# A change to a kernel

A Trainium2 kernel in Tile. Each change is traced through the code before it is run; then its result is given, and at the end why.

## The inputs

From the reference program:

~~~python
D_MODEL = 1024
BATCH = 1
SEQ = 1024
DEPTH = 1
CHUNK = 64
Q_BLOCK = 128
HEAD_DIM = 64
N_RET_HEADS = 8
N_FOX_HEADS = 8
RET_WIDTH = N_RET_HEADS * HEAD_DIM
FOX_WIDTH = N_FOX_HEADS * HEAD_DIM
MIX_WIDTH = RET_WIDTH + FOX_WIDTH
N_MEM = 256
N_XATTN_HEADS = 4
XATTN_HEAD_DIM = D_MODEL // N_XATTN_HEADS
D_FF = -(-8 * D_MODEL // (3 * 256)) * 256
ROPE_BASE = 10000.0
EPS = 1e-6
NEG_INF = -1e30
IN_SIZES = (RET_WIDTH, RET_WIDTH, RET_WIDTH, RET_WIDTH, FOX_WIDTH, FOX_WIDTH, FOX_WIDTH, N_FOX_HEADS)
IN_WIDTH = sum(IN_SIZES)
kernel_name = "hymba_retention_fox_hybrid_block"
_drawn_inputs = setup_inputs
def setup_inputs(seed: int = 0) -> dict:
    key = jax.random.key(seed)
    ks = jax.random.split(key, 24)
    f32 = jnp.float32
    D = D_MODEL
    def w(k, shape, fan_in):
        return jax.random.normal(k, shape, f32) * fan_in ** -0.5
    def gain(k, shape):
        return 1.0 + 0.02 * jax.random.normal(k, shape, f32)
    return {
        "x": jax.random.normal(ks[0], (BATCH, SEQ, D), f32),
        "mem": jax.random.normal(ks[1], (BATCH, N_MEM, D), f32),
        "g_mix": gain(ks[2], (DEPTH, D)),
        "w_in": w(ks[3], (DEPTH, D, IN_WIDTH), D),
        "b_forget": jax.random.uniform(ks[4], (DEPTH, N_FOX_HEADS), f32, 1.0, 4.0),
        "g_ret_out": gain(ks[5], (DEPTH, N_RET_HEADS, HEAD_DIM)),
        "g_fox_q": gain(ks[6], (DEPTH, HEAD_DIM)),
        "g_fox_k": gain(ks[7], (DEPTH, HEAD_DIM)),
        "w_out": w(ks[8], (DEPTH, MIX_WIDTH, D), MIX_WIDTH),
        "g_xattn": gain(ks[9], (DEPTH, D)),
        "w_xq": w(ks[10], (DEPTH, D, D), D),
        "w_xkv": w(ks[11], (DEPTH, D, 2 * D), D),
        "g_mem": gain(ks[12], (DEPTH, D)),
        "g_xq": gain(ks[13], (DEPTH, XATTN_HEAD_DIM)),
        "g_xk": gain(ks[14], (DEPTH, XATTN_HEAD_DIM)),
        "w_xo": w(ks[15], (DEPTH, D, D), D),
        "g_ffn": gain(ks[16], (DEPTH, D)),
        "w_gate": w(ks[17], (DEPTH, D, D_FF), D),
        "w_up": w(ks[18], (DEPTH, D, D_FF), D),
        "w_down": w(ks[19], (DEPTH, D_FF, D), D_FF),
    }
def setup_inputs(seed=0):
    import zlib
    import numpy as np
    out = dict(_drawn_inputs(seed))
    spreads = {}
    factors = {'g_mix': 2.878,
     'g_ret_out': 6.616,
     'g_fox_q': 8.0,
     'g_fox_k': 8.0,
     'g_xattn': 8.0,
     'g_mem': 8.0,
     'g_xq': 8.0,
     'g_xk': 8.0,
     'g_ffn': 11.866}
    for name, (base, spread) in spreads.items():
        noise = np.random.default_rng([zlib.crc32(name.encode()), seed]).standard_normal(out[name].shape)
        drawn = base * np.exp(spread * noise) if base else spread * noise
        out[name] = __import__('jax').numpy.asarray(drawn.astype(out[name].dtype))
    for name, factor in factors.items():
        out[name] = (out[name] * factor).astype(out[name].dtype)
    return out
~~~

## The kernel

This version passes the check below. Parts that the changes do not touch are left out, as marked.

~~~python
import math
from contextlib import ExitStack
import numpy as np
import concourse.bacc as bacc
import concourse.bass as bass
import concourse.tile as tile
from concourse import mybir
from concourse.bass_utils import run_bass_kernel_spmd
F32 = mybir.dt.float32
F32R = mybir.dt.float32r
AF = mybir.ActivationFunctionType
ALU = mybir.AluOpType
AX = mybir.AxisListType
PSUM = bass.MemoryType.PSUM
DRAM = bass.MemoryType.DRAM
P = 128
D = 1024
T = 1024
NT = T // P
KC = D // P
HD = 64
NP_ = 4
RW = 512
M = 256
NX = 4
XD = 256
FF = 2816
NF_ = FF // P
# ... lines 29 to 58 left out
NS = 3
NTP = 2
# ... lines 61 to 74 left out
P_TP = 200
# ... lines 76 to 81 left out
class Driver:
# ... lines 83 to 87 left out
    def spawn(self, gen, delay=0.0):
        self.threads.append([self.now + delay, None, gen])
# ... lines 90 to 101 left out
    def _ready(self, th):
        return th[0] <= self.now and (th[1] is None or th[1]())
    def run(self, main):
        line = [self.now, None, main]
        while line is not None or self.threads:
            th = next((t for t in self.threads if self._ready(t)), None)
            if th is not None:
                if not self._step(th):
                    self.threads.remove(th)
            elif line is not None and self._ready(line):
                if not self._step(line):
                    line = None
            else:
                self.now += 100.0
                if self.now > 5e6:
                    raise AssertionError("the chains wait for each other")
    def take(self, tag, n, hold):
        sl = self.slots.setdefault(tag, [0.0] * n)
        yield lambda: min(sl) <= self.now
        sl[sl.index(min(sl))] = self.now + hold * HOLD
def trace(tc, a, out):
    nc = tc.nc
    ctx = ExitStack()
    drv = Driver()
    def pool(name, bufs=1, side="left", space=None, stack=None):
        kw = dict(name=name, bufs=bufs)
        if space is not None:
            kw["space"] = space
        else:
            kw["side"] = side
        if space != DRAM:
            kw["reuse_waits"] = "tile"
        cm = tc.tile_pool(**kw)
        return (stack or ctx).enter_context(cm)
    mm, act, dve, pol, sp = nc.tensor, nc.scalar, nc.vector, nc.gpsimd, nc.sync
    prio = lambda n: tc.high_priority(offset=n)
    f32 = lambda t: t.bitcast(F32)
    TR = 109.0
    flip = lambda o, x: mm.transpose(o, x, ident)
    act.preload_act_table_set("natural_log_exp_and_others")
    NG = NT // 2
    dram = pool("scratch", space=DRAM)
# ... lines 144 to 149 stand in the diff
    sm = pool("small", 2)
    ps = pool("ps", 1, space=PSUM)
    ps_mm = lambda: ps.tile([P, 512], F32, name="ps_mm", tag="mm", bufs=2)
    ps_s = lambda: ps.tile([P, 512], F32, name="ps_s", tag="s", bufs=NS)
    ps_tp = lambda: ps.tile([P, 4, P], F32, name="ps_tp", tag="tp", bufs=NTP)
# ... lines 155 to 167 stand in the diff
        cvn[0] += 1
        return [bt(i + n, shape, name) for n, name in enumerate(names)]
    wcount = [-1]
    def split_w(raw, shape):
        n = wcount[0] % 8 if wcount[0] >= 0 else 7
        if n < 3:
            hi, lo = (bt(W_AT[n] + i, shape, name) for i, name in enumerate(("w_hi", "w_lo")))
        else:
            hi = wA.tile(shape, F32R, name="w_hi", tag="whi")
            lo = wA.tile(shape, F32R, name="w_lo", tag="wlo")
        if wcount[0] >= 0:
            wcount[0] += 1
        with prio(P_W):
            act.copy(hi, raw)
            dve.tensor_tensor(lo, raw, f32(hi), ALU.subtract)
        return hi, lo
    def fetch_rows(src, k2, width, segs):
        raw = raws.tile([P, 2, 520 if width > 512 else 512], F32, name="raw", tag="raw")
        v = src[k2 * 2 * P:(k2 + 1) * 2 * P, :].rearrange("(k p) c -> p k c", p=P)
        off = 0
        for c0, m, pitch, n in segs:
            if m == 1:
                sp.dma_start(raw[:, :, off:off + n], v[:, :, c0:c0 + n])
            else:
                s0 = c0 % pitch
                for k in range(2):
                    pieces = v[:, k, c0 - s0:c0 - s0 + m * pitch].rearrange("p (s c) -> p s c", s=m)[:, :, s0:s0 + n]
                    sp.dma_start(raw[:, k, off:off + m * n].rearrange("p (s c) -> p s c", s=m), pieces)
            off += m * n
        return raw[:, :, :width]
    def load_rows(src, k2, width, segs):
        return split_w(fetch_rows(src, k2, width, segs), [P, 2, width])
    def load_cols(src, c):
        return [load_rows(src[:, c * 512:(c + 1) * 512], k2, 512, [(0, 1, 0, 512)]) for k2 in range(KC // 2)]
    def load_full(src):
        return [load_cols(src, c) for c in range(2)]
    def prod3(o, xh, xl, wh, wl, first, last):
        mm.matmul(o, xh, wh, start=first, stop=False)
        mm.matmul(o, xh, wl, start=False, stop=False)
        mm.matmul(o, xl, wh, start=False, stop=last)
    def gemm(o, x, w, c0, c1):
        xh, xl = x
        for k in range(KC):
            wh, wl = w[k // 2]
            prod3(o, xh[:, k, :], xl[:, k, :], wh[:, k % 2, c0:c1], wl[:, k % 2, c0:c1], k == 0, k == KC - 1)
            yield 3 * (max(c1 - c0, 256) / 2.4 + 2.5), 0.0
    def rstd(ss, n, inv):
# ... lines 215 to 218 left out
        dve.tensor_scalar(ms, ss, inv, EPS, ALU.mult, ALU.add)
        act.activation(t, ms, AF.Ln)
        act.activation(y, t, AF.Exp, scale=-0.5)
        dve.tensor_tensor(t, ms, y, ALU.mult)
        dve.scalar_tensor_tensor(t, t, -0.5, y, ALU.mult, ALU.mult)
        dve.scalar_tensor_tensor(r, t, 1.5, y, ALU.add, ALU.mult)
        return r
    def transpose_split(src, n, hi, lo):
        for b in range(0, n, 4):
            yield from take_tp(1800)
            tp = ps_tp()
            for j in range(4):
                flip(tp[:, j, :], src[:, (b + j) * P:(b + j + 1) * P])
            with prio(P_TP):
                act.copy(hi[:, b:b + 4, :], tp)
                dve.tensor_tensor(lo[:, b:b + 4, :], tp, f32(hi[:, b:b + 4, :]), ALU.subtract)
            yield 4 * TR, 0.0
    def norm(xt, gbc, xs):
        ss = sm.tile([P, 1], F32, name="ss", tag="ss1")
        act.activation(xs, xt, AF.Square, accum_out=ss)
        r = rstd(ss, 1, 1.0 / D)
        dve.scalar_tensor_tensor(xs, xt, r, gbc, ALU.mult, ALU.mult)
    def bcast(dst, src):
        sp.dma_start(dst, src.unsqueeze(0).to_broadcast([P, D]))
# ... lines 243 to 246 left out
    def chunk_segs(c):
        kind, p = order[c]
        first, n = (0, 4) if kind == "r" else (4, 3)
        segs = [(first * RW + p * P, n, RW, P)]
        if c == 0:
            segs.append((7 * RW, 1, 0, 8))
        width = n * P + (8 if c == 0 else 0)
        return width, segs
    def load_chunk(c):
        if c < len(order):
            weights[c] = [load_rows(a["w_in"], k2, *chunk_segs(c)) for k2 in range(KC // 2)]
    FX = ExitStack()
    foxp = pool("fox", 1, side="right", stack=FX)
    RT = ExitStack()
    retp = pool("ret", 1, side="right", stack=RT)
    xts, hnT = {}, {}
    def x_load(t):
        xts[t] = foxp.tile([P, T], F32, name="xt", tag="s_sb", bufs=4)
        sp.dma_start(xts[t], a["x"][t * P:(t + 1) * P, :])
    def x_scale(t):
        xs = foxp.tile([P, 2, T], F32, name="xs", tag=("kst", "vst")[t % 2], bufs=1)[:, 0, :]
        norm(xts.pop(t), gmix, xs)
        return xs
    def x_parts(t, xs):
# ... lines 271 to 277 stand in the diff
    gg = foxp.tile([P, 2, T], F32, name="gg", tag="fb", bufs=1)
    gmix, grow = gg[:, 0, :], gg[0:1, 1, :]
    sp.dma_start(grow, a["g_mix"].unsqueeze(0))
    sp.dma_start(tri, a["c_tri"])
    ones = tri[0:1, :]
    x_load(0)
    sp.dma_start(ident, a["c_ident"])
    x_load(1)
    first_raw = [fetch_rows(a["w_in"], k2, *chunk_segs(0)) for k2 in range(3)]
    x_load(2)
    dmask = retp.tile([P, 8, P], F32, name="dmask")
    gqt = retp.tile([P, NP_, P], F32, name="gqt")
    kdec = retp.tile([P, 8], F32, name="kdec")
    cdec = retp.tile([P, NP_], F32, name="cdec")
    cs = retp.tile([P, NT, 2, HD // 2], F32, name="cs")
# ... lines 293 to 296 left out
    ff = retp.tile([P, NT, 8], F32, name="ff")
    def load_tables():
        sp.dma_start(cs, a["c_cs"])
        sp.dma_start(gqt, a["c_gq"])
        sp.dma_start(dmask, a["c_dmask"])
        sp.dma_start(kdec, a["c_kdec"])
        sp.dma_start(cdec, a["c_cdec"])
        sp.dma_start(gret, a["g_ret_out"].rearrange("(c h) d -> (h d) c", h=2))
        for half in range(2):
            sp.dma_start(gqk[half * HD:(half + 1) * HD, 0:1], a["g_fox_q"].unsqueeze(1))
            sp.dma_start(gqk[half * HD:(half + 1) * HD, 1:2], a["g_fox_k"].unsqueeze(1))
        dve.tensor_scalar(gqk[:, 0:1], gqk[:, 0:1], -(HD ** -0.5), None, ALU.mult)
        sp.dma_start(bf, a["b_forget"].unsqueeze(0).to_broadcast([P, 8]))
# ... lines 310 to 314 left out
    def ret_gate(p, g, ro, rg):
        n, nh = RG, 2 * RG
        r3 = lambda x: x.rearrange("p t (h d) -> p (t h) d", d=HD)
        fl = lambda x: x.rearrange("p t c -> p (t c)")
        with prio(P_GATE):
            mu = sm.tile([P, nh], F32, name="mu", tag="mu")
            vs = sm.tile([P, nh], F32, name="vs", tag="vs")
            dve.tensor_reduce(mu, r3(ro), AX.X, ALU.add)
            dve.tensor_scalar(mu, mu, 1.0 / HD, None, ALU.mult)
            pol.tensor_tensor(r3(ro), r3(ro), mu.unsqueeze(2).to_broadcast([P, nh, HD]), ALU.subtract)
            sq = retp.tile([P, n, P], F32, name="sq", tag="sq", bufs=1)
            act.activation(fl(sq), fl(ro), AF.Square)
            dve.tensor_reduce(vs, r3(sq), AX.X, ALU.add)
            r = rstd(vs, nh, 1.0 / HD)
            act.activation(fl(sq), fl(rg), AF.Exp, scale=-1.0)
            act.activation(fl(sq), fl(sq), AF.Ln, bias=1.0)
            act.activation(fl(sq), fl(sq), AF.Exp, scale=-1.0)
# ... lines 332 to 336 left out
        tp = ps_tp()
# ... lines 338 to 345 left out
    def ret_tile(p, t, v, rot, ro, prev):
        yield lambda: prev[0] == t
        yield from take_tp(1200)
        tp = ps_tp()
# ... lines 350 to 352 left out
        kT = retp.tile([P, P], F32, name="kT", tag="kT", bufs=2)
# ... lines 354 to 370 left out
        if t < NT - 1:
            yield from take_s(1100)
            kv = ps_s()
# ... lines 374 to 393 left out
    def start(w):
# ... lines 395 to 398 left out
        shape = [P, 2, first_raw[0].shape[2]]
# ... lines 400 to 406 left out
        xs = x_scale(2)
        w.append(split_w(first_raw[3], shape))
        os = [[ps_mm(), ps_mm()], [ps_s(), ps_s()]]
        for k in range(KC):
            wh, wl = w[k // 2]
            for t in range(2):
                xh, xl = hnT[t]
                for n, o in enumerate(os[t]):
                    cols = slice(n * 260, (n + 1) * 260)
# ... lines 416 to 419 left out
    def x_next(t):
        if t + 1 < NT:
            x_load(t + 1)
        xs = x_scale(t)
# ... lines 424 to 512 left out
    def fox_group(p, g, h, qa, qb, kst, vst, fb):
# ... lines 514 to 557 left out
        def transposes(jb):
            yield from take_tp(1500)
            tp = ps_tp()
# ... lines 561 to 572 left out
        def products():
            jb, ph, pl, nu, at = blocks.pop(0)
            yield lambda: drv.now >= at
            for j, u0, cols in ((jb, 0, slice(0, 256)), (jb + 1, 2, slice(0, 256) if nu == 4 else slice(P, 256))):
                u1 = min(u0 + 2, nu)
                last = j == nj - 1
# ... lines 579 to 588 left out
        mine, other = slice(h * HD, (h + 1) * HD), slice((1 - h) * HD, (2 - h) * HD)
# ... lines 590 to 598 left out
    def fox_main(c, p):
# ... lines 600 to 619 left out
        def prep(g, dups):
# ... lines 621 to 623 left out
            for i in range(2):
                t = 2 * g + i
                yield from take_tp(2200)
                tp = ps_tp()
                for j in range(3):
                    flip(tp[:, j, :], dups[i][:, 2 * j:2 * j + 2, :].rearrange("p b d -> p (b d)"))
                cols = slice(t * P, (t + 1) * P)
                act.activation(qa[:, i], tp[:, 0:2, :], AF.Identity, scale=gqk[:, 0:1])
                for h in range(2):
                    r = slice(h * HD, (h + 1) * HD)
                    act.activation(kst[:HD, h, cols], tp[r, 2, :], AF.Identity, scale=gqk[r, 1:2])
                dve.scalar_tensor_tensor(qb[:, i], tp[:, 0:2, :], gqk[:, 0:1], f32(qa[:, i]), ALU.mult, ALU.subtract)
                for h in range(2):
                    r = slice(h * HD, (h + 1) * HD)
                    dve.scalar_tensor_tensor(kst[HD:, h, cols], tp[r, 2, :], gqk[r, 1:2], f32(kst[:HD, h, cols]), ALU.mult, ALU.subtract)
                yield 3 * TR, 0.0
            yield 0.0, 1600.0 + SLACK
            parts[g] = (qa, qb)
        drv.spawn(worker(0))
        drv.spawn(worker(1))
        for g in range(NG):
            fqk = foxp.tile([P, 2, 256], F32, name="fqk", tag="fqk", bufs=1)
            for i in range(2):
                t = 2 * g + i
                o = ps_mm()
                yield from gemm(o[:, :384], hnT[t], w, 0, 384)
                with prio(P_EV):
                    act.copy(fqk[:, i, :], o[:, 0:256])
                    for h in range(2):
# ... lines 653 to 655 left out
                        act.copy(vh, vo)
                        dve.tensor_tensor(vl, vo, f32(vh), ALU.subtract)
                if c == len(order) - 1:
                    hn_free[0] = t + 1
            if g == 0:
                load_chunk(c + 1)
            with prio(P_FQK):
                ss = sm.tile([P, 8], F32, name="ss8", tag="ss8")
                dups = [foxp.tile([P, 6, HD], F32, name="dup", tag="dup", bufs=2) for _ in range(2)]
                for i in range(2):
                    sq = dups[i][:, :4, :]
                    act.activation(sq.rearrange("p a d -> p (a d)"), fqk[:, i, :], AF.Square)
                    dve.tensor_reduce(ss[:, 4 * i:4 * i + 4], sq, AX.X, ALU.add)
                r = rstd(ss, 8, 1.0 / HD)
                for i in range(2):
                    x = fqk[:, i, :].rearrange("p (a d) -> p a d", d=HD)
                    q, k = r[:, 4 * i:4 * i + 2], r[:, 4 * i + 2:4 * i + 4]
                    pol.tensor_tensor(dups[i][:, :4, :].rearrange("p (a b) d -> p a b d", b=2), x[:, :2].unsqueeze(2).to_broadcast([P, 2, 2, HD]),
# ... lines 674 to 680 stand in the diff
    xs_tile = lambda name: st["mx"].tile([P, D], F32, name=name, tag="xs", bufs=1)
    def conv(src, t):
        ot = raws.tile([P, KC, P], F32, name="of", tag="raw")
        sp.dma_start(ot, src[t // 2][:, :, (t % 2) * P:(t % 2 + 1) * P].rearrange("k p t -> p k t"))
        hi, lo = conv_pair([P, KC, P], ("cv_hi", "cv_lo"))
        act.copy(hi, ot)
        dve.tensor_tensor(lo, ot, f32(hi), ALU.subtract)
        return hi, lo, drv.now + CONVT
    def bring(src, done, need, nxt, past, room=lambda t: True):
        for t in range(NT):
            yield lambda: done[t // 2] == need and past[0] >= t - 2 and room(t)
            nxt[t] = conv(src, t)
    def out_proj(nxt, past, w, before, after, tail):
        h = st["h"]
        steps = [(0, 0), (1, 0), (0, 1), (1, 1)] + [(t, c) for t in range(2, NT - 2) for c in range(2)]
        steps += [(NT - 2, 0), (NT - 1, 0), (NT - 2, 1), (NT - 1, 1)]
        for t, c in steps:
            if c == 0:
                before(t)
            yield lambda: t in nxt and drv.now >= nxt[t][2]
            o = ps_mm()
            yield from gemm(o, nxt[t][:2], w[c], 0, 512)
            cols = slice(c * 512, (c + 1) * 512)
            dve.tensor_tensor(h[t][:, cols], o, h[t][:, cols], ALU.add)
            if c == 1:
                past[0] = t + 1
                after(t)
            if (t, c) == (NT - 1, 0):
                tail()
    w_xkv = {0: []}
    def kv_ahead():
        yield lambda: hn_free[0] > 0
        wcount[0] = 0
        for n in range(4):
            yield lambda: hn_free[0] > min(n, 2)
            w_xkv[0].append(load_rows(a["w_xkv"][:, :512], n, 512, [(0, 1, 0, 512)]))
            yield 0.0, 800.0
# ... lines 718 to 724 stand in the diff
        sp.dma_start(gx[:, :, 1], a["g_xk"].rearrange("(c p) -> p c", p=P))
        dve.tensor_scalar(gx[:, :, 0], gx[:, :, 0], XD ** -0.5, None, ALU.mult)
        for t in range(2):
            mt = raws.tile([P, D], F32, name="mt", tag="raw")
            sp.dma_start(mt, a["mem"][t * P:(t + 1) * P, :])
            hi, lo = (bt(8 + 2 * t + i, [P, KC, P], name) for i, name in enumerate(("mem_hi", "mem_lo")))
            ms = xs_tile("ms")
            norm(mt, gmem, ms)
            yield 0.0, 4000.0
            yield from transpose_split(ms, KC, hi, lo)
            memT.append((hi, lo))
    memT = []
# ... lines 737 to 750 stand in the diff
            yield from take_tp(2500)
            tp = ps_tp()
            for h_ in range(2):
                for half in range(2):
                    flip(tp[:, half * 2 + h_, :], kn[:, h_, half * P:(half + 1) * P])
            for half in range(2):
                src = tp[:, half * 2:half * 2 + 2, :]
                dh = kT_hi[:, 2 * c:2 * c + 2, half, t * P:(t + 1) * P]
                dl = kT_lo[:, 2 * c:2 * c + 2, half, t * P:(t + 1) * P]
                act.activation(dh, src, AF.Identity, scale=gx[:, half, 1:2])
                dve.scalar_tensor_tensor(dl, src, gx[:, half, 1:2], f32(dh), ALU.mult, ALU.subtract)
            knl[0] += 1
            yield 4 * TR, 0.0
        yield lambda: len(w_xkv[0]) == 4
        kv_past = [0]
        nxt, past = st["nxt_o"] = {}, [0]
        drv.spawn(bring(o_dram, o_done, 3 * NP_, nxt, past, lambda t: knl[0] == 4 and kv_past[0] >= min(t, 2)))
        for c in range(4):
            w = w_xkv.pop(c)
            for t in range(2):
                yield lambda: len(memT) > t
                o = ps_mm()
                yield from gemm(o, memT[t], w, 0, 512)
                if t == 0:
                    if c < 3:
                        w_xkv[c + 1] = load_cols(a["w_xkv"], c + 1)
                    else:
                        st["w_out"] = load_full(a["w_out"])
                if c >= 2:
                    vh = v_hi[:, t, (c - 2) * 512:(c - 1) * 512]
                    act.copy(vh, o)
                    dve.tensor_tensor(v_lo[:, t, (c - 2) * 512:(c - 1) * 512], o, f32(vh), ALU.subtract)
                else:
# ... lines 784 to 786 left out
                    act.copy(kn.rearrange("p a b -> p (a b)"), o)
                    act.activation(kq, kn, AF.Square)
                    dve.tensor_reduce(ss, kq, AX.X, ALU.add)
                    r = rstd(ss, 2, 1.0 / XD)
                    dve.tensor_tensor(kn, kn, r.unsqueeze(2).to_broadcast([P, 2, XD]), ALU.mult)
                    drv.spawn(k_heads(c, t, kn))
                if c == 3:
                    kv_past[0] = t + 1
    def wout_main():
        yield lambda: "h" in st
        gxa = gbc("gxa")
        bcast(gxa, a["g_xattn"])
        h = st["h"]
        hn = st["hn"] = {}
        def x_norm(t):
            yield lambda: t == 0 or t - 1 in xn_past
            hi, lo = conv_pair([P, KC, P], ("cv_hi", "cv_lo"))
            xs = xs_tile("xs")
# ... lines 805 to 820 left out
    def xattn_main():
        w = st.pop("w_xq")
        hn = st["hn"]
        kT_hi, kT_lo = st["kT"]
        v_hi, v_lo = st["v"]
# ... lines 826 to 828 left out
        def q_heads(t, qn):
# ... lines 830 to 834 left out
            for half in range(2):
                yield from take_tp(1900)
                tp = ps_tp()
# ... lines 838 to 844 left out
        def attend():
            for g in range(NG):
                for x2 in range(2):
# ... lines 848 to 850 left out
                    for i in range(2):
# ... lines 852 to 863 left out
                        mx = sm.tile([P, 2], F32, name="mx", tag="mx")
# ... lines 865 to 874 left out
                    for i in range(2):
                        pt, at = pts[i]
                        yield lambda: drv.now >= at
                        yield from take_tp(1800)
                        tp = ps_tp()
# ... lines 880 to 882 left out
                        cols = slice(i * P, (i + 1) * P)
                        t4 = tp.rearrange("p (y m) t -> p y m t", y=2)
                        act.copy(ph[:, :, :, cols], t4)
                        dve.tensor_tensor(pl[:, :, :, cols], t4, f32(ph[:, :, :, cols]), ALU.subtract)
                        yield 4 * TR, 0.0
                    yield 0.0, 2000.0
                    for y in range(2):
                        x = 2 * x2 + y
                        yield from drv.take("pv", 1, 3200)
                        pv = ps_pv()
                        for half in range(2):
                            c = x * XD + half * P
                            o = pv[:, half * 256:(half + 1) * 256]
                            for mc in range(2):
                                wh, wl = v_hi[:, mc, c:c + P], v_lo[:, mc, c:c + P]
                                mm.matmul(o, wh, ph[:, y, mc, :], start=mc == 0, stop=False)
                                mm.matmul(o, wh, pl[:, y, mc, :], start=False, stop=False)
                                mm.matmul(o, wl, ph[:, y, mc, :], start=False, stop=mc == 1)
                            yield 6 * TR, 0.0
                        ot = xap.tile([P, 2, 256], F32, name="x_ot", tag="x_ot", bufs=2)
                        act.copy(ot.rearrange("p a b -> p (a b)"), pv)
                        sp.dma_start(o2_dram[g][2 * x:2 * x + 2].rearrange("k p t -> p k t"), ot)
                        o2_done[g] += 1
        drv.spawn(attend())
        xq_past = [0]
        nxt, past = st["nxt_o2"] = {}, [0]
        for t in range(NT):
            if t == NT - 2:
                drv.spawn(bring(o2_dram, o2_done, NX, nxt, past, lambda t: xq_past[0] >= min(NT - 2 + t, NT)))
            yield lambda: t in hn
            x = hn.pop(t)
            qn = raws.tile([P, NX, XD], F32, name="qn", tag="raw")
            qsq = xap.tile([P, XD], F32, name="qsq", tag="qsq", bufs=1)
            ss = sm.tile([P, 4], F32, name="ss4", tag="ss4")
            for c in range(2):
                o = ps_mm()
                yield from gemm(o, x, w[c], 0, 512)
                act.copy(qn[:, 2 * c:2 * c + 2, :].rearrange("p a b -> p (a b)"), o)
                for y in range(2):
                    act.activation(qsq, o[:, y * XD:(y + 1) * XD], AF.Square, accum_out=ss[:, 2 * c + y:2 * c + y + 1])
            with prio(P_XA):
                r = rstd(ss, 4, 1.0 / XD)
                dve.tensor_tensor(qn, qn, r.unsqueeze(2).to_broadcast([P, NX, XD]), ALU.mult)
            drv.spawn(q_heads(t, qn))
            xq_past[0] = t + 1
            if t + 3 < NT:
                drv.spawn(st["x_norm"](t + 3))
            if t == NT - 2:
                st["w_xo"] = load_full(a["w_xo"])
    def xo_main():
        w = st.pop("w_xo")
        h = st["h"]
        gff = gbc("gff")
        bcast(gff, a["g_ffn"])
        f_done = st["f_done"] = [0]
        def f_norm(t):
# ... lines 939 to 1029 stand in the diff
            if c == 0:
                drv.spawn(forget_cumsum())
            if c == len(order) - 2:
                drv.slow = SLOW2
                drv.spawn(kv_ahead())
                drv.spawn(mem_ahead())
                drv.spawn(fox_end())
    def whole():
        yield from mixing()
        yield from kv_main()
        drv.slow = SLOW3
# ... lines 1041 to 1047 stand in the diff
NAMES = ["x", "mem", "g_mix", "w_in", "b_forget", "g_ret_out", "g_fox_q", "g_fox_k", "w_out", "g_xattn", "w_xq",
         "w_xkv", "g_mem", "g_xq", "g_xk", "w_xo", "g_ffn", "w_gate", "w_up", "w_down"]
def build(shapes):
    nc = bacc.Bacc("TRN2", target_bir_lowering=False, num_devices=1)
    a = {n: nc.dram_tensor(n, list(s), F32, kind="ExternalInput").ap() for n, s in shapes.items()}
    out = nc.dram_tensor("out", [T, D], F32, kind="ExternalOutput").ap()
    with tile.TileContext(nc) as tc:
        trace(tc, a, out)
    return nc
def arrays(inputs):
    m = {n: np.ascontiguousarray(np.asarray(inputs[n])[0]) for n in NAMES}
    m.update(shape_constants())
    return m
def kernel(**inputs):
    m = arrays(inputs)
    nc = build({n: v.shape for n, v in m.items()})
    r = run_bass_kernel_spmd(nc, [m], core_ids=[0])
    return r.results[0]["out"].reshape(1, T, D)
~~~

## The check

Each version is built for the chip and then run in the instruction-level simulator with its race detector on. The run must end, and the outputs must be finite and agree with the reference within bounds. A version can fail by a data race, a semaphore race, a deadlock, NaN or inf, wrong values, a read of memory that it has not written, or a refusal by the build. The simulator fills memory that was never written with NaN and refuses most reads of bytes that still belong to an earlier tile. Tile gives a tile its slot at its first write; tiles of one tag take their slots in the order in which the code first writes them, while other ready work may be reordered; a deadlock over slots is found when the kernel is built. The race detector takes semaphore waits and drains, with what follows from them, as order. Queue order serves between TensorE's matmuls and transposes, except in the row-tile case below; on another engine it does not order a compute instruction's write after an earlier compute instruction's read, whatever the distance. It also counts as data races, when nothing orders them, two engines on one PSUM bank and 32-partition quadrant, reads included; two matmuls from different row tiles of one tiling mode into one bank and quadrant; and two Pool instructions in which different Q7 cores both read or both write the same 16 partitions, the cores being counted from each operand's start partition. A wait on an engine's compute instruction covers its earlier compute instructions. Most reads of SBUF or PSUM bytes last written under another tensor's name are refused, padding included.

## Change 1, to the kernel above

~~~diff
--- before.py
+++ after.py
@@ -144,6 +144,9 @@
     o_dram = [dram.tile([KC, P, 2 * P], F32, name=f"o_dram{g}") for g in range(NG)]
     o2_dram = [dram.tile([KC, P, 2 * P], F32, name=f"o2_dram{g}") for g in range(NG)]
     f_dram = dram.tile([8, T], F32, name="f_dram")
+    GROUPS = [[list(range(f, f + n)), list(range(f + n, f + 2 * n))] for f, n in ((0, 3), (6, 3), (12, 3), (18, 2))]
+    a_dram = [[dram.tile([len(fs), P, T], F32, name=f"a_dram{g}_{i}") for i, fs in enumerate(h)] for g, h in enumerate(GROUPS)]
+    h_dram = dram.tile([NT, P, D], F32, name="h_dram")
     base = pool("base")
     raws = pool("raws", 3)
     ident = base.tile([P, P], F32, name="ident")
@@ -155,13 +158,16 @@
     ps_pv = lambda: ps.tile([P, 512], F32, name="ps_pv", tag="pv", bufs=1)
     take_s = lambda hold: drv.take("s", NS, hold)
     take_tp = lambda hold: drv.take("tp", NTP, hold)
-    wA = pool("wA", 5)
-    big = pool("big", 1)
+    halves_stack = ExitStack()
+    halves = pool("halves", 1, stack=halves_stack)
+    half = lambda i, shape, name: halves.tile(shape, F32R, name=name, tag=f"half{i}", bufs=1)
+    LW = ExitStack()
+    wA = pool("wA", 5, stack=LW)
+    big = pool("big", 1, stack=LW)
     more = [None]
     bt = lambda i, shape, name: (big if i < 8 else more[0]).tile(shape, F32R, name=name, tag=f"b{i}", bufs=1)
-    eight = lambda name: big.tile([P, 8, 1024], F32R, name=name, tag="eight", bufs=1)
     W_AT, CONV_AT = (0, 2, 4), (6, 8, 10)
-    hn_last = eight("hn_last")
+    hn_last = [half(i, [P, 4, 1024], "hn_last") for i in range(2)]
     cvn = [0]
     def conv_pair(shape, names):
         i = CONV_AT[cvn[0] % 3]
@@ -271,7 +277,7 @@
         if t < 4:
             hi, lo = (bt(2 * t + i, [P, KC, P], name) for i, name in enumerate(("hn_hi", "hn_lo")))
         else:
-            hi, lo = (hn_last[:, 2 * (t - 4) + i, :].rearrange("p (k c) -> p k c", c=P) for i in range(2))
+            hi, lo = (hn_last[(t - 4) // 2][:, 2 * (t % 2) + i, :].rearrange("p (k c) -> p k c", c=P) for i in range(2))
         yield from transpose_split(xs, KC, hi, lo)
         hnT[t] = (hi, lo)
     tri = retp.tile([P, P], F32, name="tri")
@@ -674,7 +680,7 @@
                                       q.unsqueeze(2).unsqueeze(3).to_broadcast([P, 2, 2, HD]), ALU.mult)
                     pol.tensor_tensor(dups[i][:, 4:, :], x[:, 2:], k.unsqueeze(2).to_broadcast([P, 2, HD]), ALU.mult)
             drv.spawn(prep(g, dups))
-    XA = ExitStack()
+    XA, HP, R12 = ExitStack(), ExitStack(), ExitStack()
     st = {}
     gx = base.tile([P, 2, 2], F32, name="gx")
     gbc = lambda name: st["mx"].tile([P, D], F32, name=name, tag="gbc", bufs=1)
@@ -718,7 +724,7 @@
     def mem_ahead():
         yield lambda: ret_done[0] == NP_ * NG
         RT.close()
-        st["mx"] = more[0] = pool("mx", 1)
+        st["mx"] = more[0] = pool("mx", 1, stack=LW)
         gmem = gbc("gmem")
         bcast(gmem, a["g_mem"])
         sp.dma_start(gx[:, :, 0], a["g_xq"].rearrange("(c p) -> p c", p=P))
@@ -737,14 +743,14 @@
     def fox_end():
         yield lambda: fox_left[0] == 0 and hn_free[0] == NT
         FX.close()
-        hp = pool("h", 1, side="right")
+        hp = pool("h", 1, side="right", stack=HP)
         h = [hp.tile([P, D], F32, name=f"h{t}") for t in range(NT)]
         st["h"] = h
     def kv_main():
-        kv = eight("kv")
-        kT_hi, kT_lo = st["kT"] = [kv[:, 2 * i:2 * i + 2, :].rearrange("p a (b m) -> p (a b) m", m=M)
+        kv = [half(i, [P, 4, 1024], "kv") for i in range(2)]
+        kT_hi, kT_lo = st["kT"] = [kv[0][:, 2 * i:2 * i + 2, :].rearrange("p a (b m) -> p (a b) m", m=M)
                                    .rearrange("p (x f) m -> p x f m", f=2) for i in range(2)]
-        v_hi, v_lo = st["v"] = [kv[:, 4 + 2 * i:6 + 2 * i, :] for i in range(2)]
+        v_hi, v_lo = st["v"] = [kv[1][:, 2 * i:2 * i + 2, :] for i in range(2)]
         knl = [0]
         def k_heads(c, t, kn):
             yield 0.0, 4000.0
@@ -939,91 +945,264 @@
             yield lambda: f_done[0] >= t
             xs = xs_tile("xs")
             norm(h[t], gff, xs)
+            sp.dma_start(h_dram[t], h[t])
             yield 0.0, 4500.0
             cols = slice((t % 4) * P, (t % 4 + 1) * P)
-            yield lambda: "fh" in st
-            yield from transpose_split(xs, KC, st["fh"][t // 4][:, :, cols], st["fl"][t // 4][:, :, cols])
+            yield lambda: "xr" in st
+            for b in range(2):
+                yield from take_tp(2200)
+                tp = ps_tp()
+                for j in range(4):
+                    flip(tp[:, j, :], xs[:, (4 * b + j) * P:(4 * b + j + 1) * P])
+                with prio(P_TP):
+                    act.copy(st["xr"][t // 4][:, 4 * b:4 * b + 4, cols], tp)
+                    if t < 4:
+                        hi, lo = st["x1"][b][:, :4, cols], st["x1"][b][:, 4:, cols]
+                        act.copy(hi, tp)
+                        dve.tensor_tensor(lo, tp, f32(hi), ALU.subtract)
+                yield 4 * TR, 0.0
             f_done[0] += 1
             yield 0.0, 2000.0
         def opened():
             yield lambda: all(n == NX for n in o2_done)
             XA.close()
-            hn3 = pool("hn3", 1, side="right")
-            f0 = eight("f0").rearrange("p a (b c) -> p (a b) c", c=512)
-            st["fh"] = [f0[:, :KC, :], hn3.tile([P, KC, 512], F32R, name="fh1")]
-            st["fl"] = [f0[:, KC:, :], hn3.tile([P, KC, 512], F32R, name="fl1")]
+            xrp = pool("xr", 1, side="right", stack=R12)
+            st["x1"] = [half(i, [P, 8, 512], "x1") for i in range(2)]
+            st["xr"] = [xrp.tile([P, KC, 512], F32, name=f"xr{i}") for i in range(2)]
         drv.spawn(opened())
-        yield from out_proj(*st.pop("nxt_o2"), w, lambda t: None, lambda t: drv.spawn(f_norm(t)), ffn_weights)
-    GROUP = 2
-    def load_gu(src, f):
+        yield from out_proj(*st.pop("nxt_o2"), w, lambda t: None, lambda t: drv.spawn(f_norm(t)), first_gates)
+    AHEAD = 3
+    def load_gate(f):
         raw = raws.tile([P, KC, P], F32, name="raw", tag="raw")
-        sp.dma_start(raw, src[:, f * P:(f + 1) * P].rearrange("(k p) c -> p k c", p=P))
+        sp.dma_start(raw, a["w_gate"][:, f * P:(f + 1) * P].rearrange("(k p) c -> p k c", p=P))
         return split_w(raw, [P, KC, P])
-    def ffn_weights():
-        st["w_gu"] = {f: (load_gu(a["w_gate"], f), load_gu(a["w_up"], f)) for f in range(1)}
-    def load_down(f):
-        raw = raws.tile([P, D], F32, name="raw", tag="raw")
-        sp.dma_start(raw, a["w_down"][f * P:(f + 1) * P, :])
-        return split_w(raw, [P, D])
-    def ffn_main():
-        h, f_done = st["h"], st["f_done"]
-        ws = st.pop("w_gu")
-        for f in range(1, GROUP):
-            ws[f] = (load_gu(a["w_gate"], f), load_gu(a["w_up"], f))
+    def first_gates():
+        st["gates"] = [load_gate(f) for f in range(AHEAD)]
+    def into(q, terms, first):
+        n = len(terms)
+        for k, (wh, wl, xh, xl) in enumerate(terms):
+            mm.matmul(q, wh, xh, start=first and k == 0, stop=False, skip_group_check=True)
+            mm.matmul(q, wh, xl, start=False, stop=False, skip_group_check=True)
+            mm.matmul(q, wl, xh, start=False, stop=k == n - 1, skip_group_check=True)
+            yield 700.0, 0.0
+    W1, RR = ExitStack(), ExitStack()
+    def hidden_main():
+        f_done = st["f_done"]
+        x1, xr = st["x1"], st["xr"]
+        A = {"P1": (x1[0][:, :4], x1[0][:, 4:]), "P2": (x1[1][:, :4], x1[1][:, 4:])}
+        alpha, beta, gamma, p1, s1, u2, q5, at = ({} for _ in range(8))
+        pp, wp = [None], [None]
+        def row(f):
+            if f not in at:
+                at[f] = pp[0].tile([P, T], F32, name="at", tag="at")
+            return at[f]
+        def step(f, what, w):
+            xh, xl = A[what]
+            terms = [(w[0][:, k], w[1][:, k], xh[:, k], xl[:, k]) for k in range(4)]
+            if what == "P1":
+                alpha[f] = ps_s()
+                yield from into(alpha[f], terms, True)
+                ab = raws.tile([P, 2, 512], F32, name="p1", tag="raw") if f < AHEAD else pp[0].tile([P, 2, 512], F32, name="p1", tag="p1")
+                p1[f], s1[f] = ab[:, 0, :], ab[:, 1, :]
+                act.copy(p1[f], alpha[f])
+            elif what == "P2":
+                beta[f] = ps_mm()
+                yield from into(beta[f], terms, True)
+                dve.tensor_tensor(s1[f], beta[f], p1[f], ALU.add)
+                if f >= AHEAD:
+                    act.activation(s1[f], s1[f], AF.Silu)
+            elif what == "Q5":
+                gamma[f] = ps_tp().rearrange("p a b -> p (a b)")
+                yield from into(gamma[f], terms, True)
+                q5[f] = pp[0].tile([P, 512], F32, name="q5", tag="q5")
+                act.copy(q5[f], gamma[f])
+                if f < AHEAD:
+                    act.activation(s1[f], s1[f], AF.Silu)
+            elif what == "P6":
+                yield from into(alpha[f], terms, False)
+                u2[f] = pp[0].tile([P, 512], F32, name="u2", tag="u2")
+                act.copy(u2[f], alpha[f])
+            elif what == "P7":
+                yield from into(alpha[f], terms, False)
+                c = row(f)
+                dve.tensor_tensor(c[:, 512:], q5.pop(f), alpha[f], ALU.subtract)
+            elif what == "Q3":
+                yield from into(gamma[f], terms, False)
+                c = row(f)
+                dve.tensor_tensor(c[:, :512], gamma.pop(f), u2.pop(f), ALU.subtract)
+                dve.tensor_tensor(c[:, :512], c[:, :512], s1.pop(f), ALU.mult)
+            else:
+                yield from into(alpha[f], terms, False)
+                s2 = pp[0].tile([P, 512], F32, name="s2", tag="s2")
+                act.activation(s2, alpha.pop(f), AF.Silu)
+                c = at.pop(f)
+                dve.tensor_tensor(c[:, 512:], c[:, 512:], s2, ALU.mult)
+                for g, hs in enumerate(GROUPS):
+                    for i, fs in enumerate(hs):
+                        if f in fs:
+                            sp.dma_start(a_dram[g][i][fs.index(f)], c)
         yield lambda: f_done[0] >= 4
-        fh, fl_ = st["fh"], st["fl"]
-        sn, dn = [0], [0]
-        def gate_up(f, half, aT):
-            o = []
-            yield lambda: f_done[0] >= 4 * half + 4
-            for wt, get in zip(ws[f], (ps_s, ps_mm)):
-                q = get()
-                for k in range(KC):
-                    prod3(q, wt[0][:, k, :], wt[1][:, k, :], fh[half][:, k, :], fl_[half][:, k, :], k == 0, k == KC - 1)
-                    yield 650.0, 0.0
-                o.append(q)
-            if not aT:
-                aT.extend(conv_pair([P, T], ("a_hi", "a_lo")))
-            ah, al = aT
-            sn[0] += 1
-            s = (xs_tile, gbc)[sn[0] % 2]("sg")[:, :512]
-            act.activation(s, o[0], AF.Silu)
-            dve.tensor_tensor(s, o[1], s, ALU.mult)
+        for f in range(AHEAD):
+            gh, gl = st["gates"][f]
+            yield from step(f, "P1", (gh[:, :4], gl[:, :4]))
+            yield from step(f, "P2", (gh[:, 4:], gl[:, 4:]))
+        yield lambda: f_done[0] == NT
+        LW.close()
+        wp[0] = pool("ffn_x", 1, stack=W1)
+        x11, x12, x21, x22 = (xr[i // 2][:, 4 * (i % 2):4 * (i % 2) + 4, :] for i in range(4))
+        def operand(name, raw):
+            hi, lo = (wp[0].tile([P, 4, 512], F32R, name=f"{name}{i}") for i in ("h", "l"))
+            act.copy(hi, raw)
+            dve.tensor_tensor(lo, raw, f32(hi), ALU.subtract)
+            return hi, lo
+        tmp = ExitStack()
+        s12 = pool("ffn_s", 1, stack=tmp).tile([P, 4, 512], F32, name="s12")
+        dve.tensor_tensor(s12, x21, x22, ALU.subtract)
+        A["Q5"] = operand("s1", s12)
+        pol.tensor_tensor(x21, x11, x21, ALU.subtract)
+        dve.tensor_tensor(s12, s12, x11, ALU.subtract)
+        A["P6"] = operand("s2", s12)
+        dve.tensor_tensor(x12, x12, s12, ALU.add)
+        A["Q3"] = operand("s4", x12)
+        A["P7"] = operand("s3", x21)
+        A["Q4"] = operand("x22", x22)
+        tmp.close()
+        R12.close()
+        HP.close()
+        rr = pool("ffn_w", 1, side="right", stack=RR)
+        pp[0] = pool("ffn_t", 1, stack=W1)
+        seq = []
+        for f in range(AHEAD):
+            seq += [(f, "P6"), (f, "Q3"), (f, "P7"), (f + 1, "Q5" if f + 1 < AHEAD else "P1"), (f, "Q4")]
+        seq.insert(0, (0, "Q5"))
+        for f in range(AHEAD, NF_):
+            seq += [(f, p) for p in ("P1", "Q5", "P6", "P2", "P7", "Q3", "Q4") if (f, p) not in seq]
+        raw, t13, t2 = {}, {}, {}
+        def load_w(f):
+            raw[f] = r = rr.tile([P, 4, 4, P], F32, name="raw_w", tag="raw_w", bufs=2)
+            for b, (src, k) in enumerate((("w_gate", 0), ("w_up", 0), ("w_up", 1), ("w_gate", 1))):
+                sp.dma_start(r[:, b], a[src][k * 512:(k + 1) * 512, f * P:(f + 1) * P].rearrange("(k p) c -> p k c", p=P))
+        def weights_of(f, what):
+            r = raw[f]
+            if what == "Q5":
+                t13[f] = rr.tile([P, 2, 4, P], F32, name="t13", tag="t13", bufs=1)
+                pol.tensor_tensor(t13[f], r[:, 0:2], r[:, 1:3], ALU.add)
+                x = t13[f][:, 0]
+            elif what == "P6":
+                x = t2[f] = rr.tile([P, 4, P], F32, name="t2", tag="t2", bufs=1)
+                pol.tensor_tensor(x, t13[f][:, 0], r[:, 2], ALU.add)
+            elif what == "Q4":
+                x = rr.tile([P, 4, P], F32, name="t4", tag="t4", bufs=1)
+                pol.tensor_tensor(x, t2.pop(f), r[:, 3], ALU.add)
+            elif what == "P7":
+                x = t13.pop(f)[:, 1]
+            else:
+                x = r[:, {"P1": 0, "P2": 3, "Q3": 2}[what]]
+            hi = rr.tile([P, 4, P], F32R, name="w_hi", tag="wh", bufs=RING)
+            lo = rr.tile([P, 4, P], F32R, name="w_lo", tag="wl", bufs=RING)
+            act.copy(hi, x)
+            dve.tensor_tensor(lo, x, f32(hi), ALU.subtract)
+            if what == "Q4" and f + 2 < NF_:
+                load_w(f + 2)
+            return hi, lo
+        load_w(0)
+        load_w(1)
+        made = []
+        for n, (f, what) in enumerate(seq):
+            while len(made) < min(n + RING - 2, len(seq)):
+                made.append(weights_of(*seq[len(made)]))
+            yield from step(f, what, made[n])
+            made[n] = None
+    RING = 10
+    def down_main():
+        h = {}
+        RR.close()
+        W1.close()
+        halves_stack.close()
+        dl = pool("down_l", 1)
+        dr = pool("down_r", 1, side="right")
+        raw, tmp = {}, {}
+        def load(g, name):
+            fs = GROUPS[g][(int(name[2]) if name[0] == "A" else int(name[1])) - 1]
+            half = (int(name[1]) if name[0] == "A" else int(name[2])) - 1
             cols = slice(half * 512, (half + 1) * 512)
-            act.copy(ah[:, cols], s)
-            dve.tensor_tensor(al[:, cols], s, f32(ah[:, cols]), ALU.subtract)
-        def down(fs, aT, wd, last):
-            for t in range(NT):
-                for c in range(2):
-                    dn[0] += 1
-                    q = ps_pv() if dn[0] % 3 == 0 else ps_tp().rearrange("p a b -> p (a b)")
-                    cols = slice(c * 512, (c + 1) * 512)
-                    rows = slice(t * P, (t + 1) * P)
-                    for n, f in enumerate(fs):
-                        prod3(q, aT[n][0][:, rows], aT[n][1][:, rows], wd[n][0][:, cols], wd[n][1][:, cols], n == 0, n == len(fs) - 1)
-                        yield 650.0, 0.0
-                    dve.tensor_tensor(h[t][:, cols], h[t][:, cols], q, ALU.add)
-                    if last:
-                        sp.dma_start(out[t * P:(t + 1) * P, cols], h[t][:, cols])
-        pending = None
-        for f0 in range(0, NF_, GROUP):
-            fs = list(range(f0, min(f0 + GROUP, NF_)))
-            aT = [[] for _ in fs]
-            if f0 == 0:
-                for half in range(2):
-                    for n, f in enumerate(fs):
-                        yield from gate_up(f, half, aT[n])
+            x = dr.tile([P, 3, 512], F32, name="raw_d", tag="raw_d", bufs=10)[:, :len(fs)]
+            if name[0] == "A":
+                i = GROUPS[g].index(fs)
+                sp.dma_start(x, a_dram[g][i][:, :, cols].rearrange("g p t -> p g t"))
             else:
-                for n, f in enumerate(fs):
-                    ws[f] = (load_gu(a["w_gate"], f), load_gu(a["w_up"], f))
-                    for half in range(2):
-                        yield from gate_up(f, half, aT[n])
-                    if n == 0 and pending:
-                        yield from down(*pending, False)
-                        pending = None
-            wd = [load_down(f) for f in fs]
-            pending = (fs, aT, wd)
-        yield from down(*pending, True)
+                sp.dma_start(x, a["w_down"][fs[0] * P:(fs[-1] + 1) * P, cols].rearrange("(g p) c -> p g c", p=P))
+            raw[g, name] = x
+        def combine(g, name, x, y, op):
+            t = tmp[g, name] = dl.tile([P, 3, 512], F32, name="st", tag="st", bufs=4)[:, :len(GROUPS[g][0])]
+            pol.tensor_tensor(t, x, y, op)
+        def split(x):
+            hi, lo = (dl.tile([P, 3, 512], F32R, name=f"op{i}", tag="op", bufs=12)[:, :x.shape[1]] for i in range(2))
+            act.copy(hi, x)
+            dve.tensor_tensor(lo, x, f32(hi), ALU.subtract)
+            return hi, lo
+        LOADS = {"P1": ("A11", "B11"), "Q5": ("A21", "A22", "B12"), "P6": ("B22",), "Q3": ("A12",), "P2": ("B21",)}
+        PRODUCTS = ("P1", "Q5", "P6", "Q3", "P7", "P2", "Q4")
+        def operands(g, what):
+            r = lambda name: raw[g, name]
+            t = lambda name: tmp[g, name]
+            if what == "P1":
+                return split(r("A11")) + split(r("B11"))
+            if what == "Q5":
+                combine(g, "S1", r("A21"), r("A22"), ALU.subtract)
+                combine(g, "T1", r("B11"), r("B12"), ALU.add)
+                return split(t("S1")) + split(t("T1"))
+            if what == "P6":
+                combine(g, "S2", t("S1"), r("A11"), ALU.subtract)
+                combine(g, "T2", t("T1"), r("B22"), ALU.add)
+                return split(t("S2")) + split(t("T2"))
+            if what == "Q3":
+                combine(g, "S4", r("A12"), t("S2"), ALU.add)
+                return split(t("S4")) + split(r("B22"))
+            if what == "P7":
+                combine(g, "S3", r("A11"), r("A21"), ALU.subtract)
+                combine(g, "T3", r("B12"), r("B22"), ALU.add)
+                return split(t("S3")) + split(t("T3"))
+            if what == "P2":
+                return split(r("A12")) + split(r("B21"))
+            combine(g, "T4", t("T2"), r("B21"), ALU.add)
+            return split(r("A22")) + split(t("T4"))
+        banks = [[ps_s(), ps_s(), ps_s(), ps_pv()], [ps_mm(), ps_mm()] + [ps_tp().rearrange("p a b -> p (a b)") for _ in range(2)]]
+        seq = [(g, p) for g in range(len(GROUPS)) for p in PRODUCTS]
+        loads = [(g, x) for g, p in seq for x in LOADS.get(p, ())]
+        for x in loads[:8]:
+            load(*x)
+        loaded = 8
+        made = []
+        for n, (g, what) in enumerate(seq):
+            while len(made) < min(n + 3, len(seq)):
+                m, pm = seq[len(made)]
+                made.append(operands(m, pm))
+                if m + 1 < len(GROUPS):
+                    k = {"Q5": 2, "P6": 2, "P7": 4, "P2": 6, "Q4": 8}.get(pm, 0)
+                    while loaded < 8 * (m + 1) + k:
+                        load(*loads[loaded])
+                        loaded += 1
+            if n == 0:
+                for t in range(NT):
+                    h[t] = dl.tile([P, D], F32, name=f"hh{t}")
+                    sp.dma_start(h[t], h_dram[t])
+            ah, al, bh, bl = made[n]
+            made[n] = None
+            main, other = banks[g % 2], banks[1 - g % 2]
+            qs = other if what in ("Q5", "Q3", "P2") else main
+            for i in range(4):
+                rows = slice(i * P, (i + 1) * P)
+                terms = [(ah[:, k, rows], al[:, k, rows], bh[:, k], bl[:, k]) for k in range(ah.shape[1])]
+                yield from into(qs[i], terms, what in ("P1", "Q5", "P2"))
+                h11, h12, h21, h22 = (h[i + 4 * y][:, z * 512:(z + 1) * 512] for y in range(2) for z in range(2))
+                o, op = {"P1": (h11, ALU.add), "Q5": (h22, ALU.add), "P6": (h12, ALU.subtract), "Q3": (h12, ALU.add),
+                         "P7": (h22, ALU.subtract), "P2": (h11, ALU.add), "Q4": (h21, ALU.add)}[what]
+                dve.tensor_tensor(o, o, qs[i], op)
+                if g == len(GROUPS) - 1 and what in ("Q3", "P7", "P2", "Q4"):
+                    y, z = {"Q3": (0, 1), "P7": (1, 1), "P2": (0, 0), "Q4": (1, 0)}[what]
+                    t = i + 4 * y
+                    sp.dma_start(out[t * P:(t + 1) * P, z * 512:(z + 1) * 512], o)
     def mixing():
         for c, (kind, p) in enumerate(order):
             yield from (ret_main if kind == "r" else fox_main)(c, p)
@@ -1041,7 +1220,8 @@
         yield from wout_main()
         yield from xattn_main()
         yield from xo_main()
-        yield from ffn_main()
+        yield from hidden_main()
+        yield from down_main()
     with tc.manual_schedule(engines={mybir.EngineType.PE}):
         drv.run(whole())
     ctx.close()
~~~

### Trace

Step 1, the hunks.
1. Adds GROUPS and DRAM tiles a_dram and h_dram.
2. Replaces `eight` with pool `halves` (tags half0 and half1, 16 KiB each); wA and big move to stack LW.
3. Reindexes hn_last.
4. Adds stacks HP and R12; mx goes to LW and h to HP.
5. Splits kv over the two halves.
6. f_norm saves h to h_dram, fills xr (fp32) and, for t<4, x1 (hi/lo).
7. Replaces ffn_main with hidden_main and down_main, a seven-product scheme over all eight PSUM banks with new pools.
8. Changes the calls in whole().

Step 2, hn_last and kv. t=4 gives half 0 rows 0,1; t=5 gives half 0 rows 2,3; t=7 gives half 1 rows 2,3. Old `2*(t-4)+i` ran 0..7, so nothing collides. kv[0] holds kT hi/lo as rows 0:2 and 2:4; kv[1] holds v the same way. Tags half0/half1 are written by hn_last, then kv, then x1, which is code order. hn_last is last read inside mixing(), and kv_main runs after it. x1 is made after `all(n == NX for n in o2_done)`, when every kv read has been emitted. Name shadowing: k_heads, q_heads and load use `half` as their own local; printed kv_main and opened do not assign it, so the lambda is reached.

Step 3, pool nesting. Left order is halves, wA, big, mx; `LW.close()` removes mx, big, wA. Then ffn_x, ffn_s (closed by `tmp.close()`), ffn_t; W1 closes ffn_t then ffn_x, and halves closes last. On the right, xr sits over h after XA closes; R12 closes before HP. Both are last in, first out. Which side xap uses is on a left-out line.

Step 4, does anything still need LW's tiles? Gates are read by P1/P2 of f=0..2 before the close; xs and gbc serve f_norm, and `f_done[0] == NT` precedes the close. Which tags do the gates take? Splits after the counter reset: 4+12+8+8+8=40, so n=0,1,2 and tags b0..b5. Their earlier holders are w_xo column 0, k2=0..2, last read by (NT-1,0); `tail()` runs just after that. No cycle.

Step 5, hidden algebra. xr[0] is tokens 0..511, so x11, x12, x21, x22 are (token half, k half). W blocks: B11=G0, B12=U0, B21=G1, B22=U1; raw_w order is G0,U0,U1,G1. Then t13[0]=B11+B12, t13[1]=B12+B22, T2=T1+B22, T4=T2+B21. S1=A21-A22, S2=S1-A11, S4=A12+S2, S3=A11-A21.
Test up(t0) = Q5+Q3-(P1+P6). S1·T1 - S2·T2 = S1·T1 - (S1-A11)(T1+B22) = -S1·B22 + A11·T1 + A11·B22. Adding Q3 = (A12+S1-A11)B22 leaves A11·T1 + A12·B22; subtracting P1=A11·B11 leaves A11·B12+A12·B22. Correct.
up(t1) = Q5-P1-P6-P7: the earlier remainder A11·B12 - S1·B22 + A11·B22, less (A11-A21)(B12+B22), is A21·B12 + A21·B22 - S1·B22 = A21·B12 + A22·B22. Correct.
gate(t1) = P1+P6+P7+Q4 = Q5 - up(t1) + Q4 = (A21-A22)(B11+B12) - A21·B12 - A22·B22 + A22(B11+B12+B22+B21) = A21·B11+A22·B21. Correct.
The in-place `x21, x11, x21` follows the S1 read of x21; x12 becomes S4 while P2 uses x1[1], a separate copy.

Step 6, hidden banks. alpha takes s (3 slots): f=0,1,2 hold all three, and (3,P1) comes after (0,Q4) in seq. gamma takes tp (2), Q5 to Q3. Each owns a whole bank, so a `start=True` clears no other sum's bits; the Trainium skill's page "PSUM — Partial Sum Buffer" says a start clears the bank's bits on the written quadrants and later matmuls add where the bit is set. Scalar copies between do not change bits, and Tile orders same-bank accesses. Each Vector op has one PSUM input: `q5 - alpha`, `gamma - u2`, `beta + p1`.

Step 7, hidden SBUF slots. Start: (0,Q5),(0,P6),(0,Q3),(0,P7),(1,Q5),(0,Q4). t13 (one slot): its last read is at (0,P7), before (1,Q5). t2 is freed at (0,Q4), before (1,P6). q5 is freed at P7, u2 at Q3, `at` at Q4, each before its successor. Middle f=3: P1 early, then Q5,P6,P2,P7,Q3,Q4; p1[4] follows (3,Q3). raw_w: load_w(2) at (0,Q4), after raw[0]'s last reader; raw[2] is first wanted at (2,Q5), after (1,P7). Last: f=21, `f + 2 < NF_` false. Weight ring: made reaches n+7, and slot reuse is index n-3, already emitted. p1 of f<3 takes three raw slots; no raw tile is requested after.

Step 8, space. Hidden phase in bytes: raws 12480, ident 512, halves 32768, ffn_x ten of 8192=81920, ffn_t 14336, rr 16384+8192+40960=65536; sum 207552 against about 212,800, leaving about 5,250. Remaining are gx and the small tiles, a few columns each; some widths and any further base tile are on left-out lines. The operand-building phase is 201408. Down: st 24576, op 73728, hh 32768, raw_d 61440, raws and ident 12992: 205504. These fit on what is printed.

Step 9, down algebra and indices. The same S and T signs apply with A=a by (token half, f half), B=w_down by (f half, column half). load picks fs by name[2] for A and name[1] for B; columns by the other digit. Groups cover 0..17 in sixes, then 18,19 and 20,21: all 22. main sums P1,P6,P7,Q4; other holds Q5+Q3, then P2 afresh. h12 gets -(P1+P6)+(Q5+Q3), h22 gets Q5-(P1+P6+P7), h11 P1+P2, h21 the full main. In the last group out is written after Q3, P7, P2, Q4, each the last addition to its quadrant. Group 1 swaps banks; its P1 starts in banks whose P2 was already read out.

Step 10, down slots. op: 4 per product, 12 slots, made two ahead: product n+2 reuses n-1's. raw_d: ten slots; after Q5, 8+2=10 loaded; by P7, 12 loaded with B11, A11, A21, B12, B22 finished.
Is st, four slots, a cycle? Order S1,T1,S2,T2,S4,S3,T3,T4. T4 reads T2, and a strict ring would hand T4 the slot of T2, four first-writes back. Slots come from a free pool at first write, however, and when T4 is written S4, S3 and T3 have only splits emitted earlier left to finish. At most T2 plus two others block, so a slot comes free. This closes by that rule, and is the place least comfortable.

Step 11, first writers. h_dram[t] is written in f_norm after both columns of h[t], spawned at c==1; it is read back in down_main. a_dram[g][i][j] is written at each f's Q4, all 22 before down_main. The Trainium skill's page "DMA: Bandwidth & Descriptors" says only the completion semaphore orders a later DMA on the same bytes; Tile tracks DRAM tiles and places that wait. x1 is written for t<4, its full 512 columns, before `f_done[0] >= 4`; xr for all t before use.
Pool operations touch only SBUF, all 128 partitions, so core k meets the same 16 rows each time.

Step 12, weighing. No fault was followed to its end. Riskiest is T4 reading T2 in the four-slot st tag, closed by free-pool allocation; next, the small margin of about 5,250 bytes left in the hidden phase. Numerically, the scheme adds a few roundings to three-term products and should stay within bounds. The forecast is a pass.

Verdict before the run: it passes the check (chance of passing: 77 in 100).

### Result

The version passed the check. It also gave the right result on a Trainium2 chip.

## Why change 1 passed

A near version read memory that it had not written, or went out of bounds:

~~~text
RuntimeError: Attempt to read data for sbuf tensor at_10928 (id: 1735) accessed memory that's potentially conflicting with
  - at_10902 (line 1029, 
~~~

From that version to this one:

~~~diff
--- before.py
+++ after.py
@@ -993,4 +993,8 @@
         alpha, beta, gamma, p1, s1, u2, q5, at = ({} for _ in range(8))
         pp, wp = [None], [None]
+        def row(f):
+            if f not in at:
+                at[f] = pp[0].tile([P, T], F32, name="at", tag="at")
+            return at[f]
         def step(f, what, w):
             xh, xl = A[what]
@@ -1021,11 +1025,9 @@
             elif what == "P7":
                 yield from into(alpha[f], terms, False)
-                at[f] = pp[0].tile([P, T], F32, name="at", tag="at")
-                dve.tensor_tensor(at[f][:, 512:], q5.pop(f), alpha[f], ALU.subtract)
+                c = row(f)
+                dve.tensor_tensor(c[:, 512:], q5.pop(f), alpha[f], ALU.subtract)
             elif what == "Q3":
-                yield from into(gamma[f], terms, True)
-                c = at[f] if f in at else None
-                if c is None:
-                    c = at[f] = pp[0].tile([P, T], F32, name="at", tag="at")
+                yield from into(gamma[f], terms, False)
+                c = row(f)
                 dve.tensor_tensor(c[:, :512], gamma.pop(f), u2.pop(f), ALU.subtract)
                 dve.tensor_tensor(c[:, :512], c[:, :512], s1.pop(f), ALU.mult)
~~~

The easiest place to break is the two-part row `c`. Q3 fills `c[:, :512]`, P7 fills `c[:, 512:]`, and Q4 stores the whole tile. For f = 0 to 2 the sequence puts Q3 before P7; from f = 3 P7 comes first. `row(f)` makes a tile only when `f not in at`, so whichever runs first makes it and both halves land under one name.

The near version's P7 always ran `at[f] = pp[0].tile(...)`. After Q3 that replaced the tile: the new one had only its right half written, and the store `sp.dma_start(a_dram[g][i][fs.index(f)], c)` reads all of it. `ffn_t` has one slot per tag, so the left half still belonged to the older tile. The message fits: a read of at_10928 conflicting with at_10902. It prints neither f nor the reader; likely the store at f = 0. The deciding rule, that most reads of bytes last written under another tensor's name are refused, is the check's.

The same hunk turns Q3's start flag from `True` to `False`. By the Trainium skill's PSUM page a starting matmul overwrites, which would drop Q5's sum from `gamma`; its effect on the output was not seen, since the refusal came first. The algebra of steps 5 and 9 recounts right.

The trace in hindsight. The forecast was right. Steps 5 to 7 carried it, but the tile's ownership was missed: step 7 has "`at` at Q4" as a slot release and never asks whether Q3 and P7 write one tile when their order flips at f = 3.

Step 10 is false at "At most T2 plus two others block": once T3 is written the four st slots can hold T2, S4, S3 and T3, so three others; their splits are already emitted, so one frees.

The byte sums of step 8, 207552 and 205504, recount. The pass settles the doubts over st and the about 5,250 bytes left. Step 3 (xap's side), step 4's 40 splits (`w_xq`) and step 8 rested partly on left-out lines.

To carry over. Where two stages fill halves of one tile and their order differs between loop trips, check for both orders that the later stage reuses the tile the earlier one made, and that the whole-tile read names it.
